# A change to a kernel

A Trainium2 kernel in raw Bass. Each change is traced through the code before it is run; then its result is given, and at the end why.

## The inputs

From the reference program:

~~~python
D_MODEL = 1024
BATCH = 1
SEQ = 512
DEPTH = 2
CHUNK = 64
Q_BLOCK = 128
EPS = 1e-6
NEG_INF = -1e30
MLA_HEADS = 8
QK_NOPE = 64
QK_ROPE = 32
V_HEAD = 64
Q_LORA = 256
KV_LORA = 128
ROPE_THETA = 10000.0
MLA_WIDTH = MLA_HEADS * V_HEAD
POOL_WINDOWS = (2, 4, 8, 16)
POOL_GROUPS = 4
POOL_GROUP_DIM = 64
POOL_WIDTH = POOL_GROUPS * POOL_GROUP_DIM
POOL_MAX_WIN = 16
SGU_BLOCK = 128
SGU_GROUPS = 4
SGU_GROUP_DIM = 64
SGU_WIDTH = SGU_GROUPS * SGU_GROUP_DIM
CONV_K = 3
CONV_WIDTH = 256
N_BRANCH = 4
D_FF = ((8 * D_MODEL + 3 * 256 - 1) // (3 * 256)) * 256
IN_SIZES = (Q_LORA, KV_LORA, QK_ROPE, POOL_WIDTH, SGU_WIDTH, SGU_WIDTH,
            CONV_WIDTH, CONV_WIDTH, CONV_WIDTH, N_BRANCH * D_MODEL)
IN_WIDTH = sum(IN_SIZES)
N_A = DEPTH // 2
N_B = DEPTH - N_A
LEFT_CHUNKS = 8
BAND = (LEFT_CHUNKS + 1) * CHUNK
PAD = LEFT_CHUNKS * CHUNK
D_RNN = D_MODEL
LRU_BLOCKS = 8
LRU_BW = D_RNN // LRU_BLOCKS
CONV_W = 4
LRU_C = 8.0
N_HEADS = 16
HEAD_DIM = D_MODEL // N_HEADS
def setup_inputs(seed=0):
    out = dict(first_inputs(seed))
    for name, value in second_inputs(seed + 1).items():
        if name != "x":
            out[name + "_2"] = value
    return out
def setup_inputs(seed=0):
    import zlib
    import numpy as np
    out = dict(_drawn_inputs(seed))
    spreads = {}
    factors = {'g_cq': 6.738,
     'g_ckv': 4.102,
     'a_norm_2': 4.298,
     'a_conv_b_2': 3.94,
     'a_b_gate_2': 8.0,
     'kv_norm_2': 8.0,
     'k_norm_2': 8.0,
     'b_norm_2': 8.0,
     'b_q_norm_2': 8.0,
     'b_rel_bias_2': 8.0}
    for name, (base, spread) in spreads.items():
        noise = np.random.default_rng([zlib.crc32(name.encode()), seed]).standard_normal(out[name].shape)
        drawn = base * np.exp(spread * noise) if base else spread * noise
        out[name] = __import__('jax').numpy.asarray(drawn.astype(out[name].dtype))
    for name, factor in factors.items():
        out[name] = (out[name] * factor).astype(out[name].dtype)
    return out
~~~

## The kernel

This version passes the check below. Parts that the changes do not touch are left out, as marked.

~~~python
import concourse.bass as bass
from concourse import mybir
from contextlib import ExitStack
F32 = mybir.dt.float32
F32R = mybir.dt.float32r
ALU = mybir.AluOpType
ACT = mybir.ActivationFunctionType
AX = mybir.AxisListType
P = 128
S = 512
D = 1024
DT = D // P
# ... lines 13 to 18 left out
UNIT = 8 * P
# ... lines 20 to 23 left out
WSLOTS = 4
# ... lines 25 to 80 left out
def build(nc, xT, w_all, vecs, cossin, win_fix, pool_w, sgu_wT, sgu_b, sgu_g, bias2, outT):
# ... lines 82 to 90 left out
    KB = 1024
    X = at("X", [P, DT, S], F32, room(16 * KB))
    w_hi = at("w_hi", [P, WSLOTS, UNIT], F32R, room(WSLOTS * 4 * KB))
    ow = room(WSLOTS * 4 * KB)
    w_raw = at("w_raw", [P, WSLOTS, UNIT], F32, ow)
    w_lo = at("w_lo", [P, WSLOTS, UNIT], F32R, ow)
# ... lines 97 to 173 left out
    with ctx:
# ... lines 175 to 178 left out
        w_hi_ready, w_lo_ready, w_used, unit_out = sem("w_hi_ready"), sem("w_lo_ready"), sem("w_used"), sem("unit_out")
        w_lo_half = sem("w_lo_half")
# ... lines 181 to 214 left out
        st_sum, st_hi, st_lo = sem("st_sum"), sem("st_hi"), sem("st_lo")
# ... lines 216 to 219 left out
        def f(ap):
            return ap.bitcast(F32)
# ... lines 222 to 281 left out
        def pair_unit(U0, i, w, j=0):
            return i * 16 + (U0 + 4 + 4 * w + j)
# ... lines 284 to 289 left out
        def up_unit(U0, j):
            return U0 + j if j < 4 else U0 + 4 * (j // 2) - 4 + j % 2
# ... lines 292 to 298 left out
            return i * 8 + ((2 * WINDOWS + 1) * n + 2 * w + d // 2 + 1)
        def half_out(n, i, w, d):
            return i * 8 + ((2 * WINDOWS - 2) * n + 2 * w + d // 2 + 1)
        block = ctx.enter_context(nc.Block())
        @block.sync
        def _(eng):
            eng.dma_start(V[:], vecs).then_inc(consts_loaded, 16)
            eng.dma_start(w_raw[:, 0, :], w_all[0]).then_inc(w_loaded[0], 16)
            for k in range(DT):
                eng.dma_start(X[:, k, :], xT[k * P:(k + 1) * P, :]).then_inc(x_loaded[k], 16)
            for s in range(1, WSLOTS):
                eng.dma_start(w_raw[:, s, :], w_all[s]).then_inc(w_loaded[s], 16)
            eng.dma_start(CS[:], cossin).then_inc(tables_loaded, 16)
            eng.dma_start(winfix[:], win_fix).then_inc(tables_loaded, 16)
            with eng.Fori(1, NU // WSLOTS) as i:
                for s in range(WSLOTS):
                    eng.wait_ge(w_used, i * WSLOTS + (s - WSLOTS + 1))
                    eng.dma_start(w_raw[:, s, :], w_all[bass.ds(i * WSLOTS + s, 1)].rearrange("o p n -> (o p) n")).then_inc(w_loaded[s], 16)
            for k in range(DT):
                eng.wait_ge(x_done, XDONE["mlp1"] + k + 1)
                eng.dma_start(outT[k * P:(k + 1) * P, :], X[:, k, :]).then_inc(stored, 16)
            eng.wait_ge(stored, 16 * DT)
        @block.gpsimd
        def _(eng):
            made = [0]
            def make(ins):
                made[0] += 1
                ins.then_inc(consts_made, 1)
                eng.wait_ge(consts_made, made[0])
            make(eng.memset(ident[:], 0.0))
            make(eng.affine_select(out=ident[:], in_=ident[:], compare_op=ALU.not_equal, fill=1.0, base=0,
                                   pattern=[[-1, P]], channel_multiplier=1))
            make(eng.memset(ones[:], 1.0))
            make(eng.memset(ones64[:], 0.0))
            make(eng.memset(ones64[0:64, 0:64], 1.0))
            make(eng.memset(ones64[64:128, 64:128], 1.0))
            for rows, value, lo in ((Qh[96:128, :], 1.0, 0), (Kh[96:128, :], NEG, 64)):
                make(eng.memset(rows, value))
                make(eng.affine_select(out=rows, in_=rows, compare_op=ALU.is_ge, fill=0.0, base=-lo,
                                       pattern=[[1, S]], channel_multiplier=-P))
                make(eng.affine_select(out=rows, in_=rows, compare_op=ALU.is_ge, fill=0.0, base=lo + 63,
                                       pattern=[[-1, S]], channel_multiplier=P))
            def low(u, s):
                eng.wait_ge(w_hi_ready, u + 1)
                nc.gpsimd.tensor_tensor(w_lo[:, s, 0:UNIT // 2], w_raw[:, s, 0:UNIT // 2], f(w_hi[:, s, 0:UNIT // 2]),
                                        ALU.subtract).then_inc(w_lo_half, 1)
                nc.gpsimd.tensor_tensor(w_lo[:, s, UNIT // 2:UNIT], w_raw[:, s, UNIT // 2:UNIT], f(w_hi[:, s, UNIT // 2:UNIT]),
                                        ALU.subtract).then_inc(w_lo_ready, 1)
            def lows(a, b):
                first, last = -(-a // WSLOTS), b // WSLOTS
                for u in range(a, first * WSLOTS):
                    low(u, u % WSLOTS)
                with eng.Fori(first, last) as i:
                    for s in range(WSLOTS):
                        low(i * WSLOTS + s, s)
                for u in range(last * WSLOTS, b):
                    low(u, u % WSLOTS)
            def pooled(name):
                n, b, pb, t, on_pe = NORMS[name]
                eng.wait_ge(std_ready, n)
                for k in range(t - 1):
                    eng.wait_ge(sqp_ready, pb + k + 1)
                    if k == 0:
                        i = nc.gpsimd.tensor_copy(ACC[:], SQ[:, k % 2, :])
                    else:
                        eng.wait_ge(sq_pooled, pb + k)
                        i = nc.gpsimd.tensor_tensor(ACC[:], ACC[:], SQ[:, k % 2, :], ALU.add)
                    i.then_inc(sq_pooled, 1)
                eng.wait_ge(sq_pooled, pb + t - 1)
                eng.sem_inc(sq_pooled, 1)
# ... lines 369 to 379 stand in the diff
                        eng.wait_ge(st_hi, q * 3 + (m + 1))
                    nc.gpsimd.tensor_tensor(sums_of(E_lo, w, o), sums_of(E_raw, w, o), f(E_hi[:, w % 2, o:o + 1, :]),
                                            ALU.subtract).then_inc(st_lo if m else w_lo_ready, 1)
            def low_mlp(n, U0):
                def window(i, w):
                    low_pair(n, U0, i, w)
                    for j in (2, 3):
                        low(pair_unit(U0, i, w, j), (U0 + j) % WSLOTS)
                for w in range(PLAIN, 4):
                    window(0, w)
                with eng.Fori(1, QUARTERS - 1) as i:
                    for w in range(4):
                        window(i, w)
                window(QUARTERS - 1, 0)
                for u in range(U0 + 56, U0 + U_MLP):
                    low(u, u % WSLOTS)
            at = 0
            for name, u0 in DOUBLE:
                lows(at, u0 + 4)
                pooled(name)
                at = u0 + 4
            lows(at, UM0 + 4 + 4 * PLAIN)
            low_mlp(0, UM0)
            lows(UK, UO)
            low(UO, 0)
            low(UO + 1, 1)
            def widened(h):
                eng.wait_ge(inv_ready, h + 1)
                if h >= 2:
                    eng.wait_ge(t_done, 2 * H1 + h - 1)
                nc.gpsimd.tensor_copy(spread_inv[:, h % 2, :].rearrange("p (q c) -> p q c", c=64),
                                      st[:, h % 2, 12:16, None].to_broadcast([P, 4, 64])).then_inc(inv_wide, 1)
            widened(0)
            widened(1)
            for h in range(H2):
                if h + 2 < H2:
                    widened(h + 2)
                eng.wait_ge(hi_ready, SPLIT["att2"] + h + 1)
                nc.gpsimd.tensor_tensor(of_tiles(Y_lo, h // 2, h), scaled2(h), f(of_tiles(Y_hi, h // 2, h)), ALU.subtract).then_inc(lo_ready, 1)
                if h in (4, 7):
                    low(UO + 2 + (h > 4), 2 + (h > 4))
            lows(UO + 4, UM1 + 4 + 4 * PLAIN)
            low_mlp(1, UM1)
        @block.scalar
        def _(act):
            def split_weights(u, c):
                if isinstance(u, int) and u >= NU:
                    return
                act.wait_ge(w_loaded[c % WSLOTS], (u - (c % WSLOTS)) * (16 // WSLOTS) + 16)
                nc.scalar.activation(w_hi[:, c % WSLOTS, :], w_raw[:, c % WSLOTS, :], ACT.Copy).then_inc(w_hi_ready, 1)
            def tick(u, c=None):
                split_weights(u + AHEAD, (u if c is None else c) + AHEAD)
            def norm_tile(name, src, ready, k, split, dst):
                n, b, pb, t, on_pe = NORMS[name]
                if ready is x_loaded:
                    act.wait_ge(x_loaded[k], 16)
                else:
                    act.wait_ge(ready[0], ready[1] + k + 1)
                if on_pe:
                    nc.scalar.activation(dst(k), src(k), ACT.Copy, scale=v(name, k)).then_inc(hi_ready, 1)
                    if k >= 2:
                        act.wait_ge(sq_pooled, pb + k - 1)
                    nc.scalar.activation(SQ[:, k % 2, :], src(k), ACT.Square).then_inc(sqp_ready, 1)
                    return
                if b + k >= 2:
                    act.wait_ge(sq_added, b + k - 1)
                nc.scalar.activation(SQ[:, (b + k) % 2, :], src(k), ACT.Square).then_inc(sq_ready, 1)
                if split:
                    nc.scalar.activation(dst(k), src(k), ACT.Copy, scale=v(name, k)).then_inc(hi_ready, 1)
# ... lines 449 to 745 left out
            gelu(6)
            tick(UAO)
            lru_hi(2)
            gelu(7)
            for k in range(3, DT):
                lru_hi(k)
            def tokens_split(n, k):
                nc.scalar.activation(T_raw[:, 0:3:2, k, :], X[:, k, :].rearrange("p (h c) -> p h c", c=HS), ACT.Copy,
                                     scale=v(f"mlp{n}", k)).then_inc(t_raw, 1)
            for k in range(1, DT):
                tick(UAO + k)
                x_tile("mlp0", "a_out")(k - 1)
                if k <= 4:
                    tokens_split(0, k - 1)
            def mlp(n, U0):
                x_tile(f"mlp{n}", "b_out" if n else "a_out")(DT - 1)
                tick(U0)
                norm_root(f"mlp{n}", D)
                def hi_second(i, w):
                    u, c = pair_unit(U0, i, w), U0
                    act.wait_ge(*loads(u, c))
                    nc.scalar.activation(w_hi[:, c % WSLOTS, S:UNIT], w_raw[:, c % WSLOTS, S:UNIT], ACT.Copy).then_inc(w_hi_ready, 1)
                def hi_unit(i, w, j):
                    split_weights(pair_unit(U0, i, w, j), U0 + j)
                def hi_sum(i, w, o, m=1):
                    act.wait_ge(st_sum, pair_at(n, i, w) * 4 + (o + m))
                    nc.scalar.activation(E_hi[:, w % 2, o:o + m, :], sums_of(E_raw, w, o, m), ACT.Copy).then_inc(st_hi, 1)
                def copied(i, w, which):
                    q, u = pair_at(n, i, w), pair_unit(U0, i, w)
                    if which == COPY_G:
                        if not isinstance(q, int) or q:
                            act.wait_ge(st_lin, q * 2)
                        act.wait_ge(w_used, u + 1)
                    elif which == COPY_R1:
                        act.wait_ge(w_used, u + 2)
                    else:
                        act.wait_ge(st_mm, q * 4 + (1 if which == COPY_V else 2))
                    b = {COPY_G: BANK_G, COPY_V: BANK_V}.get(which, BANK_R)
                    nc.scalar.activation(cp[:, which, :], ps[:, b, 0:HS], ACT.Copy).then_inc(st_copy, 1)
                def squared(i, w, a):
                    act.wait_ge(st_lin, pair_at(n, i, w) * 2 + (a + 1))
                    nc.scalar.activation(XS[:, a, :], fb[:, a, :], ACT.Square).then_inc(src_ready, 1)
                    nc.scalar.activation(Y_hi[:, up_tile(w, 1 - a), :], fb[:, a, :], ACT.Square).then_inc(hi_ready, 1)
                def relu(j):
                    act.wait_ge(w_used, up_unit(U0, j) + 1)
                    nc.scalar.activation(fa[:, j % 2, :], ps[:, up_bank(U0, j), :], ACT.Relu).then_inc(f_act, 1)
                def up_hi(j):
                    act.wait_ge(src_ready, SRC[f"mlp{n}"] + j + 1)
                    nc.scalar.activation(Y_hi[:, j % 8, :], XS[:, j % 2, :], ACT.Copy).then_inc(hi_ready, 1)
                def window(i, w, last=False):
                    hi_unit(i, w, 3)
                    copied(i, w, COPY_G)
                    copied(i, w, COPY_R1)
                    copied(i, w, COPY_V)
                    if last:
                        hi_unit(i, w, 4)
                        hi_unit(i, w, 5)
                    else:
                        hi_second(i, w + 1)
                        hi_unit(i, w, 5)
                        hi_sum(i, w + 1, S1_)
                        hi_sum(i, w + 1, S2_)
                    copied(i, w, COPY_R2)
                    if not last:
                        hi_sum(i, w + 1, S4_, 2)
                    squared(i, w, 0)
                    hi_unit(i, w, 6)
                    squared(i, w, 1)
                def hi_tokens(*ts):
                    act.wait_ge(t_sum, n + 1)
# ... lines 816 to 826 stand in the diff
                tick(U0 + 8)
                hi_tokens(1)
                tick(U0 + 9)
                relu(6)
                up_hi(6)
                hi_second(0, PLAIN)
                hi_tokens(2)
                relu(7)
                up_hi(7)
                hi_unit(0, PLAIN, 1)
                hi_sum(0, PLAIN, S1_)
                hi_sum(0, PLAIN, S2_)
                hi_sum(0, PLAIN, S4_, 2)
                hi_unit(0, PLAIN, 2)
                for w in range(PLAIN, 4):
                    window(0, w)
                with act.Fori(1, QUARTERS - 1) as i:
                    for w in range(4):
                        window(i, w)
                window(QUARTERS - 1, 0, True)
                split_weights(U0 + 59, U0 + 59)
                relu(30)
                up_hi(30)
                split_weights(U0 + 60, U0 + 60)
                relu(31)
                up_hi(31)
                split_weights(U0 + 61, U0 + 61)
                split_weights(U0 + 62, U0 + 62)
                for k in range(7):
                    if n == 0:
                        x_tile("kv_norm", "mlp0")(k)
                    if k in (1, 3, 5):
                        split_weights(U0 + 63 + k // 2, U0 + 63 + k // 2)
            mlp(0, UM0)
            act.dma_start(rel_bias[:], bias2).then_inc(bias_loaded, 16)
            x_tile("kv_norm", "mlp0")(DT - 1)
            tick(UK)
            norm_root("kv_norm", D, by_token=True)
            def head_raw(i, u, b, dst, scale):
                act.wait_ge(w_used, u + 1)
                if i >= 2:
                    act.wait_ge(hn_mm, i - 1)
                nc.scalar.activation(SQ[:, i % 2, :], ps[:, b, :], ACT.Square)
                nc.scalar.activation(dst, ps[:, b, :], ACT.Copy, scale=scale).then_inc(hn_sq, 1)
            def head_root(i):
                act.wait_ge(hn_mean, i + 1)
                nc.scalar.activation(hn[:, 1, :], hn[:, 0, :], ACT.Sqrt).then_inc(hn_root, 1)
            def head_row(i):
                act.wait_ge(hn_inv, i + 1)
                if i:
                    act.wait_ge(hn_turned, i)
                nc.scalar.activation(XS[:, 0, :].rearrange("p (n d) -> p n d", d=HD2), hn[:, 2, :, None].to_broadcast([P, 8, HD2]), ACT.Copy).then_inc(hn_row, 1)
            act.wait_ge(sq_added, NORMS["mlp1"][1])
            for t in range(8):
                if t:
                    tick(UK + t)
                    head_root(t - 1)
                    head_row(t - 1)
                head_raw(t, UK + t, (UK + t) % 4, K1[:, t, :], 1.0)
            tick(UVV)
            head_root(7)
            head_row(7)
            for u in range(UVV + 1, UVV + 8):
                tick(u)
                if u >= UVV + 5:
                    for k in range(2 * (u - UVV - 5), 2 * (u - UVV - 5) + 2):
                        act.wait_ge(w_used, u)
                        nc.scalar.activation(H_hi[:, k, :], X[:, k, :], ACT.Copy, scale=v("b_norm", k)).then_inc(hi_ready, 1)
            act.wait_ge(w_used, UVV + 8)
            for k in (6, 7):
# ... lines 897 to 917 left out
        def _(pe):
# ... lines 919 to 923 left out
            def unit(u, c, out, xh, xl, tiles, free, ready=None, squares=None, step=1, made=lo_ready, by_half=False):
                pe.wait_ge(w_lo_half if by_half else w_lo_ready, u + 1)
# ... lines 926 to 928 left out
                for k in range(tiles):
# ... lines 930 to 933 left out
                    if by_half and k == tiles // 2:
                        pe.wait_ge(w_lo_ready, u + 1)
                    m = three(out, w_hi[:, s, k * P:(k + 1) * P], w_lo[:, s, k * P:(k + 1) * P], xh(k), xl(k), k == 0, k == tiles - 1)
                m.then_inc(w_used, 1)
            def product(u, k, xh, xl):
                s = u % WSLOTS
                return three(ps[:, s, :], w_hi[:, s, k * P:(k + 1) * P], w_lo[:, s, k * P:(k + 1) * P], xh(k), xl(k), k == 0, k == DT - 1)
            def high_products(u, k, xh):
                s = u % WSLOTS
                MM(ps[:, s, :], w_hi[:, s, k * P:(k + 1) * P], xh(k), start=k == 0, stop=False)
                MM(ps[:, s, :], w_lo[:, s, k * P:(k + 1) * P], xh(k), start=False, stop=False)
            def low_product(u, k, xl):
                s = u % WSLOTS
                return MM(ps[:, s, :], w_hi[:, s, k * P:(k + 1) * P], xl(k), start=False, stop=k == DT - 1)
            def in_pairs(u0, xh, xl, made, ready):
                for u in (u0, u0 + 1):
                    pe.wait_ge(w_lo_ready, u + 1)
# ... lines 951 to 958 left out
            def together(u0, n, xh, xl, ready, summed, wide=5):
                for k in range(wide):
                    pe.wait_ge(hi_ready, ready + k + 1)
                    for u in range(u0, u0 + n):
                        if k == 0:
                            pe.wait_ge(w_lo_ready, u + 1)
# ... lines 965 to 982 left out
            def join_late(u0, n, xh, xl, ready, wide=5, late=1):
                last = u0 + n - 1
                pe.wait_ge(w_lo_ready, last)
                pe.wait_ge(unit_out, last - 4)
                for k in range(wide):
# ... lines 988 to 990 left out
                    if k == late:
                        pe.wait_ge(w_lo_ready, last + 1)
# ... lines 993 to 1094 left out
            def o_tile(k):
                s = UO % WSLOTS
                if k == 0:
                    pe.wait_ge(w_lo_ready, UO + 1)
                    pe.wait_ge(s_free, H2)
                pe.wait_ge(lo_ready, SPLIT["att2"] + 2 * (k + 1))
                return three(ps[:, s, :], w_hi[:, s, k * P:(k + 1) * P], w_lo[:, s, k * P:(k + 1) * P], Y_hi[:, k, :], Y_lo[:, k, :], k == 0, k == DT - 1)
# ... lines 1102 to 1122 left out
            def project(l, u, o, keys):
                pe.wait_ge(w_lo_ready, u + 1)
                s = u % WSLOTS
                for out, c, tiles in ((o, 0, (0, 1)), (o + 1, 2 * P, (2,)))[:1 + keys]:
                    if o:
                        freed(l, out)
                    for n, k in enumerate(tiles):
                        c0 = c + n * P
                        m = three(ps[:, bank(out), :], w_hi[:, s, c0:c0 + P], w_lo[:, s, c0:c0 + P], C_hi[:, k, :], C_lo[:, k, :], n == 0, n == len(tiles) - 1)
                    m.then_inc(w_used if c or not keys else part_mm, 1)
            def slot(l, h):
# ... lines 1134 to 1152 left out
                pe.wait_ge(w_lo_ready, u + 1)
                if h == 0:
                    pe.wait_ge(lo_ready, SPLIT[f"conv{l}"] + 2)
                for y in range(3):
                    freed(l, O["y"][y])
                    for n in range(2):
                        c0 = (2 * y + n) * P
                        m = three(ps[:, bank(O["y"][y]), :], w_hi[:, u % 4, c0:c0 + P], w_lo[:, u % 4, c0:c0 + P],
# ... lines 1161 to 1171 left out
            def attended(l):
                for q in range(U_YA):
                    u = first_units(l)["ya"] + q
                    pe.wait_ge(w_lo_ready, u + 1)
                    for e in range(2):
                        o = YA0 + 2 * q + e
                        freed(l, o)
                        for k in range(4):
# ... lines 1180 to 1182 left out
                            m = three(ps[:, bank(o), :], w_hi[:, u % 4, c0:c0 + P], w_lo[:, u % 4, c0:c0 + P], Y_hi[:, k, :], Y_lo[:, k, :], k == 0, k == 3)
# ... lines 1184 to 1188 left out
            for l in range(L1):
# ... lines 1190 to 1229 left out
                pe.wait_ge(w_lo_ready, u + 1)
                pe.wait_ge(out_free, N_OUT1 * l + 2)
                for i in range(4):
                    t = slice(i * P, (i + 1) * P)
                    o = ps[:, bank(2 + i), :]
                    MM(o, C_hi[:, 2, t], w_hi[:, u % 4, 0:S], start=True, stop=False)
                    MM(o, C_hi[:, 2, t], w_lo[:, u % 4, 0:S], start=False, stop=False)
                    m = MM(o, C_lo[:, 2, t], w_hi[:, u % 4, 0:S], start=False, stop=True)
# ... lines 1238 to 1261 left out
            def gelu_unit(n):
                if n < 4:
                    pe.wait_ge(unit_out, U_REC[4 + (n - B2) % 4] + 1)
                else:
                    pe.wait_ge(gelu_in, n - 3)
                unit(U_GELU[n], U_GELU[n], ps[:, n % 4, :], Hh, Hl, 8, None)
            def gates(q):
                u = U_GATE[q // 2]
                pe.wait_ge(w_lo_ready, u + 1)
                if q:
                    pe.wait_ge(lru_sig, q)
                else:
                    pe.wait_ge(std_ready, NORMS["a_norm"][0] + 1)
                    pe.wait_ge(src_ready, SRC["rec"] + 4)
                for n in (2 * q, 2 * q + 1):
                    pe.wait_ge(lo_ready, SPLIT["rec"] + n + 1)
                    for e in range(2):
                        c0 = (2 * (n % 4) + e) * P
                        m = three(ps[:, 4 + 2 * (n % 2) + e, :], w_hi[:, u % 4, c0:c0 + P], w_lo[:, u % 4, c0:c0 + P], Y_hi[:, n, :], Y_lo[:, n, :], True, True)
                m.then_inc(w_used if q % 2 else lru_mm, 1)
            for k in (4, 5, 6):
                rec_unit(k)
            gates(0)
            rec_unit(7)
            gates(1)
            gelu_unit(0)
            gates(2)
            gelu_unit(1)
            gates(3)
            for n in range(2, DT):
                gelu_unit(n)
            join_late(UAO, 3, Yh, Yl, SPLIT["lru"])
            gemm(UAO + 3, DT - 3, Yh, Yl)
            def half_product(bank, wh, wl, xh, xl, fresh=True):
                for k in range(4):
                    c = slice(k * P, (k + 1) * P)
                    m = three(ps[:, bank, 0:HS], wh[:, c], wl[:, c], xh(k), xl(k), fresh and k == 0, k == 3, not fresh)
                return m
            def tokens(t):
                return (lambda k: T_hi[:, t, k, :]), (lambda k: T_lo[:, t, k, :])
            def half_of_h(k0, h):
                r = slice(h * HS, (h + 1) * HS)
                return (lambda k: H_hi[:, k0 + k, r]), (lambda k: H_lo[:, k0 + k, r])
            def mlp(n, U0):
                def slot_part(c, a):
                    s = c % WSLOTS
                    return w_hi[:, s, a * S:(a + 1) * S], w_lo[:, s, a * S:(a + 1) * S]
                def sum_part(w, o):
                    return E_hi[:, w % 2, o, :], sums_of(E_lo, w, o)[:, 0, :]
                def down(c, a, b, y0, start=True, stop=True):
                    wh, wl = slot_part(c, a)
                    for k in range(4):
                        r = slice(k * P, (k + 1) * P)
                        m = three(ps[:, b, :], wh[:, r], wl[:, r], Y_hi[:, y0 + k, :], Y_lo[:, y0 + k, :], start and k == 0, stop and k == 3)
                    return m
                def window(i, w, plain=False, first=False):
                    u, q = pair_unit(U0, i, w), pair_at(n, i, w)
                    c, y0 = U0, down_tile(w, 0)
                    later = not isinstance(q, int) or q > 0
                    def half_down(d):
                        j = 2 + d // 2
                        if d == 0:
                            pe.wait_ge(unit_out, u)
                            if w % 2 == 0:
                                pe.wait_ge(lo_ready, i * 8 + (SPLIT[f"mlp{n}"] + 4 + 2 * w))
                        pe.wait_ge(w_lo_ready if d % 2 else w_lo_half, u + j + 1)
                        down(c + j, d % 2, d, y0).then_inc(w_used if d % 2 else d_mm, 1)
                    if plain:
                        for j in range(2):
                            unit(u + j, c + j, ps[:, (BANK_Q, BANK_G)[j], :], Hh, Hl, 8, u - 2 if w else None)
# ... lines 1332 to 1344 stand in the diff
                    pe.wait_ge(w_lo_ready, u + 1)
                    if later:
                        pe.wait_ge(st_lin, q * 2)
                    half_product(BANK_R, *slot_part(c + 1, 0), *half_of_h(0, 0)).then_inc(w_used, 1)
                    pe.wait_ge(w_lo_ready, u + 2)
                    if first:
                        pe.wait_ge(t_lo_v, 4 * n + 2)
                    half_product(BANK_V, *sum_part(w, S1_), *tokens(0)).then_inc(st_mm, 1)
                    half_down(0)
                    pe.wait_ge(st_lo, q * 3 + 1)
                    pe.wait_ge(st_copy, q * 4 + 2)
                    if first:
                        pe.wait_ge(t_lo_v, 4 * n + 3)
                    half_product(BANK_R, *sum_part(w, S2_), *tokens(1), fresh=False).then_inc(st_mm, 1)
                    pe.wait_ge(st_lo, q * 3 + 2)
                    pe.wait_ge(st_copy, q * 4 + 3)
                    half_product(BANK_V, *sum_part(w, S4_), *half_of_h(4, 1), fresh=False).then_inc(st_mm, 1)
                    half_down(1)
                    pe.wait_ge(st_lo, q * 3 + 3)
                    pe.wait_ge(st_copy, q * 4 + 4)
                    if first:
                        pe.wait_ge(t_lo_v, 4 * n + 4)
                    half_product(BANK_R, *sum_part(w, S3_), *tokens(2), fresh=False).then_inc(st_mm, 1)
                    half_down(2)
                    half_down(3)
                for j in range(4):
                    unit(U0 + j, U0 + j, ps[:, (U0 + j) % 4, :], Hh, Hl, 8, U0 + j - 3, None if j else SPLIT[f"mlp_in{n}"])
                    if j == 0:
                        norm(f"mlp{n}")
                for w in range(4):
                    window(0, w, plain=w < PLAIN, first=w == PLAIN)
                with pe.Fori(1, QUARTERS - 1) as i:
                    for w in range(4):
                        window(i, w)
                window(QUARTERS - 1, 0)
                u = U0 + 56
                for j in range(2):
                    unit(u + j, u + j, ps[:, (BANK_Q, BANK_G)[j], :], Hh, Hl, 8, u - 1)
                pe.wait_ge(unit_out, u)
                pe.wait_ge(w_lo_half, u + 3)
                down(u + 2, 0, 0, 0, stop=False)
                pe.wait_ge(w_lo_ready, u + 3)
                down(u + 2, 1, 1, 0, stop=False).then_inc(w_used, 1)
                pe.wait_ge(lo_ready, SPLIT[f"mlp{n}"] + 32)
                for c, banks in ((u + 3, (2, 3)), (u + 4, (BANK_Q, BANK_G)), (u + 5, (0, 1))):
                    if c == u + 4:
                        pe.wait_ge(unit_out, u + 2)
                    pe.wait_ge(w_lo_half, c + 1)
                    down(c, 0, banks[0], 4, start=c < u + 5).then_inc(d_mm, 1)
                    pe.wait_ge(w_lo_ready, c + 1)
                    down(c, 1, banks[1], 4, start=c < u + 5).then_inc(w_used, 1)
                unit(u + 6, u + 6, ps[:, 2, :], Yh, Yl, 8, u + 3)
                unit(u + 7, u + 7, ps[:, 3, :], Yh, Yl, 8, u + 4)
            mlp(0, UM0)
            def head_sums(i):
                pe.wait_ge(hn_sq, i + 1)
                if i:
                    pe.wait_ge(hn_mean, i)
                else:
                    pe.wait_ge(eps_ready, 1)
                for j in range(4):
                    m = MM(ps[:, 7, 2 * j:2 * j + 2], SQ[:, i % 2, j * P:(j + 1) * P], ones64[:, 0:P:HD2], start=True, stop=True)
                m.then_inc(hn_mm, 1)
            def head_turn(i):
                pe.wait_ge(hn_row, i + 1)
                if i:
                    pe.wait_ge(hn_done, i)
                for j in range(4):
                    m = nc.tensor.transpose(ps[:, 6, j * P:(j + 1) * P], XS[:, 0, j * P:(j + 1) * P], ident[:])
                m.then_inc(hn_turned, 1)
            def between(i, at=4):
                def one(k):
                    if k == at:
                        if i % 8 >= 2:
# ... lines 1419 to 1433 left out
            for half in range(2):
                for q in range(4):
                    u = UVV + 4 * half + q
                    pe.wait_ge(w_lo_ready, u + 1)
# ... lines 1438 to 1442 left out
                    for k in range(2):
                        wh, wl = w_hi[:, u % 4, k * S:(k + 1) * S], w_lo[:, u % 4, k * S:(k + 1) * S]
# ... lines 1445 to 1479 left out
        def _(dve):
# ... lines 1481 to 1501 left out
            def lo_gain(split, k, src, gain, hi, lo):
                dve.wait_ge(hi_ready, SPLIT[split] + k + 1)
                VE.scalar_tensor_tensor(lo, src, gain, f(hi), ALU.mult, ALU.subtract).then_inc(lo_ready, 1)
# ... lines 1505 to 1660 left out
            def attended(l):
                def low(m):
                    dve.wait_ge(merged_hi, l * DT + m + 1)
                    VE.tensor_tensor(M_lo[:, m, :], XS[:, m % 2, :], f(M_hi[:, m, :]), ALU.subtract).then_inc(merged_lo, 1)
# ... lines 1665 to 1679 left out
            def lo_of(split, k, dst, src, hi):
                dve.wait_ge(hi_ready, SPLIT[split] + k + 1)
                VE.tensor_tensor(dst, src, f(hi), ALU.subtract).then_inc(lo_ready, 1)
                dve.wait_ge(lo_ready, SPLIT[split] + k + 1)
            dve.wait_ge(consts_loaded, 16)
            for l in range(L1):
# ... lines 1686 to 1720 left out
                for q, W in ((0, SA), (1, SB)):
                    r = slice(64 * q, 64 * q + 64)
                    link(VE.tensor_tensor(W[r, :, 16:32], W[r, :, 16:32], winfix[r, :, :], ALU.mult))
                    for t in range(2):
                        link(VE.scalar_tensor_tensor(W[r, t, 16:528], W[r, t, 16:528], V[r, VCOL["inv_win"] + t:VCOL["inv_win"] + t + 1],
                                                     A[r, 4 + t, :], ALU.mult, ALU.subtract))
# ... lines 1727 to 1742 left out
                for t in range(2):
                    dve.wait_ge(hi_ready, SPLIT[f"pool{l}"] + t + 1)
                    for q in range(2):
                        r = slice(64 * q, 64 * q + 64)
                        i = VE.scalar_tensor_tensor(Y_lo[r, 4 + t, :], ps[r, POOL_BANK[2 * t + q], :], V[r, VCOL[f"pool_scale{l}"] + t:VCOL[f"pool_scale{l}"] + t + 1],
                                                    f(Y_hi[r, 4 + t, :]), ALU.mult, ALU.subtract)
# ... lines 1749 to 1781 left out
                def ffn(size, u0, i, off, lk, last=False):
# ... lines 1783 to 1785 left out
                    for j in range(size):
# ... lines 1787 to 1798 left out
                        VE.tensor_tensor(Y_lo[:, j, :], XS[:, j % 2, :], f(Y_hi[:, j, :]), ALU.subtract).then_inc(lo_ready, 1)
# ... lines 1800 to 1916 left out
            gelu_out(6)
            recur(7)
            product(2)
            gelu_out(7)
            for n in range(3, DT):
                product(n)
            lru_lo(7)
            def add_to_x(u, k, name):
                dve.wait_ge(w_used, u + 1)
                VE.tensor_tensor(X[:, k, :], X[:, k, :], ps[:, u % 4, :], ALU.add).then_inc(x_done, 1)
                dve.wait_ge(x_done, XDONE[name] + k + 1)
                dve.sem_inc(unit_out, 1)
            def token_sums(n, k):
                g1, g2 = v(f"mlp{n}", k), v(f"mlp{n}", k + 4)
                early_, late = X[:, k + 4, 0:HS], X[:, k + 4, HS:S]
                dve.wait_ge(t_raw, 4 * n + k + 1)
                link(VE.scalar_tensor_tensor(T_raw[:, 0, k, :], X[:, k, HS:S], g1, T_raw[:, 0, k, :], ALU.mult, ALU.subtract))
                VE.scalar_tensor_tensor(T_raw[:, 2, k, :], late, g2, T_raw[:, 2, k, :], ALU.mult, ALU.subtract)
                link(VE.scalar_tensor_tensor(T_raw[:, 1, k, :], late, g2, T_raw[:, 0, k, :], ALU.mult, ALU.subtract))
                i = VE.scalar_tensor_tensor(T_raw[:, 3, k, :], early_, g2, T_raw[:, 1, k, :], ALU.mult, ALU.subtract)
                if k == 3:
                    i.then_inc(t_sum, 1)
            for k in range(8):
                add_to_x(UAO + k, k, "a_out")
                add_squares("mlp0", k)
                x_lo("mlp_in0", "mlp0", k)
            def mlp(n, U0):
                def low_tokens(t, h):
                    dve.wait_ge(t_hi, 4 * n + h)
                    VE.tensor_tensor(T_lo[:, t, :, :], T_raw[:, t, :, :], f(T_hi[:, t, :, :]), ALU.subtract).then_inc(t_lo_v, 1)
                def up(j):
                    dve.wait_ge(f_act, L1 * FT + UPS * n + (j if j < UPS - 2 else j + UPS - 32) + 1)
                    dve.sem_inc(unit_out, 1)
                    k0 = SPLIT[f"mlp{n}"] + j + 1
                    link(VE.tensor_tensor(fb[:, 0, :], fa[:, j % 2, :], RS[:], ALU.mult))
                    VE.tensor_tensor(XS[:, j % 2, :], fb[:, 0, :], fb[:, 0, :], ALU.mult).then_inc(src_ready, 1)
                    dve.wait_ge(src_ready, SRC[f"mlp{n}"] + j + 1)
                    dve.wait_ge(hi_ready, k0)
                    VE.tensor_tensor(Y_lo[:, j % 8, :], XS[:, j % 2, :], f(Y_hi[:, j % 8, :]), ALU.subtract).then_inc(lo_ready, 1)
                    dve.wait_ge(lo_ready, k0)
                def weight_sum(i, w, o):
                    q, c = pair_at(n, i, w), U0
                    second, first = c % WSLOTS, (c + 1) % WSLOTS
                    a21, a22 = w_raw[:, second, None, 0:S], w_raw[:, second, None, S:UNIT]
                    a11, a12 = w_raw[:, first, None, 0:S], w_raw[:, first, None, S:UNIT]
                    s1, s2 = sums_of(E_raw, w, S1_), sums_of(E_raw, w, S2_)
                    if o == S1_:
                        if not isinstance(q, int) or q >= 2:
                            dve.wait_ge(st_mm, q * 4 - 4)
                        dve.wait_ge(*loads(pair_unit(U0, i, w), c))
                        x = VE.tensor_tensor(s1, a21, a22, ALU.add)
                    elif o == S2_:
                        dve.wait_ge(*loads(pair_unit(U0, i, w, 1), c + 1))
                        dve.wait_ge(st_sum, q * 4 + 1)
                        x = VE.tensor_tensor(s2, s1, a11, ALU.subtract)
                    elif o == S4_:
                        dve.wait_ge(st_sum, q * 4 + 2)
                        x = VE.tensor_tensor(sums_of(E_raw, w, S4_), a12, s2, ALU.subtract)
                    else:
                        x = VE.tensor_tensor(sums_of(E_raw, w, S3_), a11, a21, ALU.subtract)
                    x.then_inc(st_sum, 1)
                def c11(i, w):
                    dve.wait_ge(st_copy, pair_at(n, i, w) * 4 + 2)
                    VE.tensor_tensor(fa[:, 0, 0:HS], ps[:, BANK_Q, 0:HS], cp[:, COPY_R1, :], ALU.add).then_inc(st_c, 1)
                def c12(i, w):
                    q = pair_at(n, i, w)
                    dve.wait_ge(st_copy, q * 4 + 4)
                    dve.wait_ge(st_mm, q * 4 + 3)
                    VE.tensor_tensor(fa[:, 0, HS:S], ps[:, BANK_V, 0:HS], cp[:, COPY_R2, :], ALU.add).then_inc(st_c, 1)
                def c2(i, w):
# ... lines 1987 to 1995 stand in the diff
                def low(i, w, a):
                    k = up_tile(w, 1 - a)
                    dve.wait_ge(hi_ready, i * 8 + (SPLIT[f"mlp{n}"] + 4 + 2 * w + a + 1))
                    VE.tensor_tensor(Y_lo[:, k, :], XS[:, a, :], f(Y_hi[:, k, :]), ALU.subtract).then_inc(lo_ready, 1)
                def down(i, w, d):
                    m = 4 * (w % 2) + d
                    if d % 2:
                        dve.wait_ge(w_used, pair_unit(U0, i, w, 2 + d // 2) + 1)
                    else:
                        dve.wait_ge(d_mm, down_half(n, i, w, d))
                    VE.tensor_tensor(X[:, m, :], X[:, m, :], ps[:, d, :], ALU.add).then_inc(unit_out if d % 2 else d_out, 1)
                def downs_end(i, w):
                    dve.wait_ge(d_out, half_out(n, i, w, 0))
                    down(i, w, 2)
                    down(i, w, 3)
                    dve.wait_ge(d_out, half_out(n, i, w, 2))
                    dve.wait_ge(unit_out, pair_unit(U0, i, w, 4))
                def window(i, w, last=False):
                    c11(i, w)
                    if not last:
                        weight_sum(i, w + 1, S1_)
                        weight_sum(i, w + 1, S2_)
                    down(i, w, 0)
                    if not last:
                        weight_sum(i, w + 1, S4_)
                        weight_sum(i, w + 1, S3_)
                    c12(i, w)
                    linear(i, w, 0)
                    down(i, w, 1)
                    low(i, w, 0)
                    c2(i, w)
                    linear(i, w, 1)
                    dve.wait_ge(d_out, half_out(n, i, w, 0))
                    down(i, w, 2)
                    low(i, w, 1)
                    down(i, w, 3)
                    dve.wait_ge(d_out, half_out(n, i, w, 2))
                    dve.wait_ge(unit_out, pair_unit(U0, i, w, 4))
                link(root(f"mlp{n}", RS[:]))
                up(0)
                token_sums(n, 0)
                up(1)
                token_sums(n, 1)
                up(2)
                up(3)
                token_sums(n, 2)
                up(4)
                token_sums(n, 3)
                up(5)
                down(0, 0, 0)
                down(0, 0, 1)
                low_tokens(3, 1)
                downs_end(0, 0)
                low_tokens(0, 2)
                up(6)
                weight_sum(0, PLAIN, S1_)
                low_tokens(1, 3)
                up(7)
                for o in (S2_, S4_, S3_):
                    weight_sum(0, PLAIN, o)
                down(0, 1, 0)
                down(0, 1, 1)
                low_tokens(2, 4)
                downs_end(0, 1)
                for w in range(PLAIN, 4):
                    window(0, w)
                with dve.Fori(1, QUARTERS - 1) as i:
                    for w in range(4):
                        window(i, w)
                window(QUARTERS - 1, 0, last=True)
# ... lines 2066 to 2120 left out
            for q in range(4):
                hs = slice(4 * q, 4 * q + 4)
                link(VE.tensor_tensor(rel_bias[:, hs, :], rel_bias[:, hs, :], far[:, hs, None].to_broadcast([P, 4, 2 * P]), ALU.subtract))
# ... lines 2124 to 2157 left out
def lay_out(inp):
# ... lines 2159 to 2165 left out
    def unit(parts):
        u = np.zeros((P, UNIT), np.float32)
# ... lines 2168 to 2216 left out
    def mlp(l):
        up, down = inp["w_up_2"][l], inp["w_down_2"][l]
        def downs(e, ms):
# ... lines 2220 to 2223 left out
        for e in range(1, STAGES):
            for h in range(2):
                for j in range(2):
                    unit(column(up, cols((4 * e + 2 * h + j) * P)))
                downs(e - 1, (4 * h, 4 * h + 2)[:1 if e == STAGES - 1 and h else 2])
        downs(STAGES - 1, (0, 2, 4))
# ... lines 2230 to 2287 left out
~~~

## The check

Each version is built for the chip and then run in the instruction-level simulator with its race detector on. The run must end, and the outputs must be finite and agree with the reference within bounds. A version can fail by a data race, a semaphore race, a deadlock, NaN or inf, wrong values, a read of memory that it has not written, or a refusal by the build. The simulator fills memory that was never written with NaN and refuses most reads of bytes that still belong to an earlier tile.

## Change 1, to the kernel above

~~~diff
--- before.py
+++ after.py
@@ -369,11 +369,13 @@
             def low_pair(n, U0, i, w):
                 u, q, c = pair_unit(U0, i, w), pair_at(n, i, w), U0 + 4 + 4 * w
                 s2, s1 = c % WSLOTS, (c + 1) % WSLOTS
+                eng.wait_ge(w_hi_ready, u + 1)
+                eng.wait_ge(st_sum, q * 4 + 1)
+                nc.gpsimd.tensor_tensor(w_lo[:, s2, S:UNIT], w_raw[:, s2, S:UNIT], f(w_hi[:, s2, S:UNIT]), ALU.subtract).then_inc(w_lo_half, 1)
                 eng.wait_ge(w_hi_ready, u + 2)
                 eng.wait_ge(st_sum, q * 4 + 3)
                 nc.gpsimd.tensor_tensor(w_lo[:, s1, S:UNIT], w_raw[:, s1, S:UNIT], f(w_hi[:, s1, S:UNIT]), ALU.subtract).then_inc(w_lo_half, 1)
                 eng.wait_ge(st_sum, q * 4 + 4)
-                nc.gpsimd.tensor_tensor(w_lo[:, s2, S:UNIT], w_raw[:, s2, S:UNIT], f(w_hi[:, s2, S:UNIT]), ALU.subtract).then_inc(w_lo_half, 1)
                 nc.gpsimd.tensor_tensor(w_lo[:, s1, 0:S], w_raw[:, s1, 0:S], f(w_hi[:, s1, 0:S]), ALU.subtract).then_inc(w_lo_ready, 1)
                 for m, o in enumerate((S1_, S2_, S4_, S3_)):
                     if m < 3:
@@ -816,11 +818,9 @@
                     for t in ts:
                         nc.scalar.activation(T_hi[:, t, :, :], T_raw[:, t, :, :], ACT.Copy).then_inc(t_hi, 1)
                 for j in range(6):
-                    if j:
-                        tick(up_unit(U0, j))
                     relu(j)
+                    tick(U0 + j + 1)
                     up_hi(j)
-                tick(U0 + 6)
                 hi_tokens(3)
                 tick(U0 + 7)
                 hi_tokens(0)
@@ -1332,13 +1332,12 @@
                         for d in range(4):
                             half_down(d)
                         return
-                    pe.wait_ge(w_lo_half, u + 1)
+                    pe.wait_ge(w_lo_half, u + 2)
                     if first:
                         pe.wait_ge(unit_out, u - 2)
                     if later:
                         pe.wait_ge(st_c, q * 2)
                     half_product(BANK_Q, *slot_part(c + 1, 1), *half_of_h(4, 0))
-                    pe.wait_ge(w_lo_half, u + 2)
                     if first:
                         pe.wait_ge(t_lo_v, 4 * n + 1)
                     half_product(BANK_G, *slot_part(c, 1), *tokens(3)).then_inc(w_used, 1)
@@ -1987,9 +1986,9 @@
                     dve.wait_ge(st_mm, pair_at(n, i, w) * 4 + 4)
                     VE.tensor_tensor(fa[:, 1, HS:S], ps[:, BANK_R, 0:HS], cp[:, COPY_V, :], ALU.add).then_inc(unit_out, 1)
                     VE.tensor_tensor(fa[:, 1, 0:HS], ps[:, BANK_R, 0:HS], cp[:, COPY_G, :], ALU.add).then_inc(unit_out, 1)
-                def linear(i, w, a, downs=1):
+                def linear(i, w, a):
                     if a:
-                        dve.wait_ge(unit_out, pair_unit(U0, i, w, 2 + downs))
+                        dve.wait_ge(unit_out, pair_unit(U0, i, w, 3))
                     else:
                         dve.wait_ge(st_c, pair_at(n, i, w) * 2 + 2)
                     VE.scalar_tensor_tensor(fb[:, a, :], fa[:, a, :], 0.0, RS[:], ALU.max, ALU.mult).then_inc(st_lin, 1)
~~~

### Trace

1. Hunks in order.
- `low_pair` (GpSimd): the subtraction into `w_lo[:, s2, S:UNIT]` moves first, behind `w_hi_ready >= u+1` and `st_sum >= 4q+1`. The `s1` second half is now the second `w_lo_half` increment.
- `mlp` on ScalarE: the `tick` calls of the six-step loop become `tick(U0 + j + 1)`, placed between `relu(j)` and `up_hi(j)`.
- PE `window`: one wait `w_lo_half >= u+2` before BANK_Q replaces the waits for u+1 and u+2.
- VectorE `linear`: the parameter `downs=1` goes.

2. `w_raw` and `w_lo` both sit at `ow`, so the moved subtraction destroys raw a22. Does a later sum still read it? S1 = a21 + a22, S2 = s1 - a11, S4 = a12 - s2, S3 = a11 - a21. Only S1 reads a22. VectorE issues S1, S2, S4, S3, and `x.then_inc(st_sum, 1)` is on each; four per pair makes 4q+1 the completion of S1 (q=0: 1; q=5: 21). The PSUM page of the Trainium skill states that VectorE's queue is strict FIFO and engine-attached increments fire on completion. S3's read of a21 is in columns 0:S, which the moved write does not touch.

3. ScalarE also reads raw a22, in `hi_second`, which increments `w_hi_ready`. Units before u give u increments, so u+1 is that activation. For U0+12 the preceding splits must end at U0+11, which is where `tick(U0 + 9)` lands with AHEAD of 2; that constant is not printed, but `hi_second(0, PLAIN)` following directly agrees with it (PLAIN is 2, by the plain windows 0 and 1 on VectorE). So `w_hi` and raw a22 are both settled.

4. Could one of the sums be stored inside a22's bytes? The layout of `sums_of` is left out. The earlier order read raw a22 after `st_sum >= 4q+4`, when all four sums were written, so a sum there would have ruined that operand. The range is also free of old readers: the slot's DMA waits on `w_used`, and raw and low halves share it.

5. The `s1` second half keeps `w_hi_ready >= u+2` and `st_sum >= 4q+3`; S4, the only sum reading a12, is the third. The `s1` first half keeps 4q+4, after S3's read of a11. Both guards stand unchanged.

6. PE consumption. Each unit adds one `w_lo_half`; entering the pair the count is u. Now u+1 means `s2` and u+2 means both. BANK_Q reads `slot_part(c + 1, 1)` = s1, and waiting only u+1 would have been wrong, but the line is `pe.wait_ge(w_lo_half, u + 2)`. BANK_G reads s2 under the same wait. Later `half_down` waits of u+3 and u+4 count the same totals. All increments come from GpSimd and no clear is involved.

7. Can the merged wait or earlier GpSimd waits close a cycle? The old second half needed `st_sum >= 4q+4` before u+2; now u+2 needs only 4q+3. The new waits, u+1 and 4q+1, are smaller values of conditions `low_pair` already required. For window w+1 the sums come from VectorE's window w, whose S4 follows `down(i, w, 0)`, fed by PE's `half_down(0)` in window w, ahead of the next pair's wait. No cycle appears.

8. Ticks. `up_unit` gives U0+0..U0+5 for j=0..5 (j=4: 8-4 = 4; j=5: 5). Old ticks were U0+1..U0+5 and then U0+6; new ones are U0+1..U0+6, so the split order and `w_hi_ready` totals match.

9. Could a tick now block `up_hi(j)` for ever? With AHEAD 2, j=0 splits U0+3, whose load waits `w_used >= U0`; j=3 splits U0+6, load at U0+3; j=5 splits U0+8, load at U0+5. `relu(j)` has already seen `w_used >= U0+j+1`. Even a lead of 3 needs just U0+j+1. No down unit, hence no `lo_ready` from `up_hi`, is involved.

10. `fa[:, j%2]` reuse: `relu(j)` still follows `up_hi(j-1)`, whose `src_ready` wait follows VectorE's reads for j-2. `hi_tokens(3)` still waits `t_sum`, raised before VectorE's `up(5)`. Order of `hi_ready` increments is kept.

11. `linear` is called only with a=0 or 1 and no `downs`; 2+1 = 3 is the same unit.

12. Weighing: no fault found. The riskiest access is the early overwrite of a22, closed by `eng.wait_ge(st_sum, q * 4 + 1)` together with `eng.wait_ge(w_hi_ready, u + 1)`. The forecast is a pass, with the hidden `sums_of` and AHEAD as residual doubt.

Verdict before the run: it passes the check (chance of passing: 93 in 100).

### Result

The version failed with a data race.

~~~text
RaceCondition: Single-core race (core 0)
WRITE(w_raw_51) without proper synchronization with prior op READ(w_raw_51) which is DVE instruction #1156, but this WRITE is only synchronized with DVE instructions through #1155. The current op is SDMA packets on HWDGE queue of SP (qSPDynamicHW) engines 0,1,2,3,4,5,6,7,8,9,10,11,12,13,14,15 (#343 on engine 0).
Prior Instruction I-21227 : DVE TensorTensor out=[dt.float32@E_raw0_96_set+1536:[[2048, 128], [1, 512]]] in=[dt.float32@w_raw_51_set+1024:[[4096, 128], [1, 512]], dt.float32@w_raw_51_set:[[4096, 128], [1, 512]]] op=AluOpType.subtract  update:S[st_sum]++1
Current Instruction I-157 :  SP DMACopy out=[dt.float32@w_raw_51_set:[[4096, 128], [1, 1024]], R64[SP_bcreg0_lo:SP_bcreg0_hi]] in=[dt.float32@w_all_set:R[SP_tmp_155][[1024, 128], [1, 1024]], R64[SP_bcreg0_lo:SP_bcreg0_hi]] queue=qSPDynamicHW mode=Copy oob_is_err=True cce_op=AluOpType.bypass single_packet=False ant_dge_precooked=True  update:S[w_loaded0]+=16
~~~

## Trying a fix

The prior read is DVE #1156, the S3 sum `a11 - a21`: its update is `st_sum`, and its second input is `w_raw` slot 0, columns 0:S. The write is SP's reload of that whole slot. For unit u+4 SP waits for `w_used >= u + 1`, which `half_product(BANK_G, ...)` raises. That product waits for `w_lo_half >= u + 2`. The change put s2's half first, behind `4q+1`, so count u+2 is now s1's half, behind `4q+3`. S3 is sum 4q+4, so nothing on this path covers it; the old second increment did. While SP waits only for `w_used`, a repair must put S3 before `w_used` u+1. Raising the s1 guard to 4q+4 does so and leaves s2's early half alone. Slot s1 is released behind `w_lo_ready >= u + 1`, already past 4q+4. `low_pair` serves both layers.

~~~diff
--- before.py
+++ after.py
@@ -374,7 +374,6 @@
                 nc.gpsimd.tensor_tensor(w_lo[:, s2, S:UNIT], w_raw[:, s2, S:UNIT], f(w_hi[:, s2, S:UNIT]), ALU.subtract).then_inc(w_lo_half, 1)
                 eng.wait_ge(w_hi_ready, u + 2)
-                eng.wait_ge(st_sum, q * 4 + 3)
+                eng.wait_ge(st_sum, q * 4 + 4)
                 nc.gpsimd.tensor_tensor(w_lo[:, s1, S:UNIT], w_raw[:, s1, S:UNIT], f(w_hi[:, s1, S:UNIT]), ALU.subtract).then_inc(w_lo_half, 1)
-                eng.wait_ge(st_sum, q * 4 + 4)
                 nc.gpsimd.tensor_tensor(w_lo[:, s1, 0:S], w_raw[:, s1, 0:S], f(w_hi[:, s1, 0:S]), ALU.subtract).then_inc(w_lo_ready, 1)
                 for m, o in enumerate((S1_, S2_, S4_, S3_)):
~~~

S3 now precedes `w_lo_half` u+2, hence BANK_G's `w_used` u+1 and SP's reload. No count changes. BANK_Q now waits behind S3 too, but S3 follows S4 on VectorE with no wait between them in `window`, and for the first pair S3 precedes `down(0, 1, 0)`; neither depends on this pair's products. No cycle appears. The left-out layout and a second race behind the first remain as doubt. Chance of passing: 93 in 100.

The patched version passed the check.

The run confirms that S3 lay outside the order before the refill; the patched version was not run on a chip. The patch cures the fault, since 4q+4 now stands before both BANK_G and its `w_used` increment. It gives up the overlap of S3 with s1's second-half subtraction and, in each MLP's first pair, with BANK_Q; s2's early half stays. A `pe.wait_ge(st_sum, q * 4 + 4)` just before BANK_G would order S3 too and spare that overlap.

## Why change 1 failed

The deciding rule comes from the code: the refill of a slot must be ordered after every reader of that slot. SP waits only for `w_used` before it, so here the counted `w_used` increment must follow S3 as well, not only the reads of the product that carries it. Before the change, `eng.wait_ge(st_sum, q * 4 + 4)` stood ahead of the second `w_lo_half` increment and protected S3.

On a chip the order is equally missing, and a refill landing during S3 would corrupt the sum. VectorE issues S3 straight after S4, while the refill needs a GpSimd subtraction and two half products first, so whether it would ever strike is unclear; not run.

The trace in hindsight. Step 7 held the decisive fact, "now u+2 needs only 4q+3", and used it only to look for a cycle. Step 2 dismissed S3 because its a21 "is in columns 0:S, which the moved write does not touch"; that tested the `w_lo` write and not the whole-slot refill by `eng.dma_start(w_raw[:, s, :], ...)`. Step 4 named that DMA and its wait on `w_used`, yet only for earlier readers. Step 5's "Both guards stand unchanged" was true of the two s1 halves but overlooked that 4q+4 no longer stood before either `w_lo_half` increment, and step 6 checked only operand readiness.

Tracing BANK_G's `w_used` increment back through u+2 to 4q+3, then asking whether the fourth sum reads slot `second`, would have shown the race that step 12 missed. The patched version changes just that link of the chain.

To carry over. When a producer is moved ahead of a semaphore wait, list what that wait also protected through the chain to the buffer's release: each reader of the weight slot must still be ordered before its refill, which here means before a `w_used` increment that SP's wait counts, since SP waits for nothing else.
